# Splitting the SBUF working set into attention-phase and feed-forward-phase tile pools that reuse the same space

A Trainium2 kernel in Tile, reviewed for correctness before it was run.

## The reference

~~~python
import math
import jax, jax.numpy as jnp
from jax import lax
import numpy as np
D_MODEL = 1024
BATCH = 1
SEQ = 512
DEPTH = 2
HEAD_DIM = 64
A_HEADS = 6
A_PAIRS = ((128, 1), (512, 4), (2048, 16))
B_HEADS = 4
B_QK_DIM = 32
B_V_DIM = 2 * B_QK_DIM
C_HEADS = 6
C_Q_LORA = 256
C_KV_LORA = 128
C_NOPE = 64
C_ROPE = 32
C_V = 64
ROPE_THETA = 10000.0
MIX_WIDTH = (A_HEADS + B_HEADS + C_HEADS) * HEAD_DIM
A_COLS = 3 * A_HEADS * HEAD_DIM
B_COLS = B_HEADS * (2 * 2 * B_QK_DIM + B_V_DIM)
C_COLS = C_Q_LORA + C_KV_LORA + C_ROPE
IN_COLS = A_COLS + B_COLS + C_COLS
NUM_BUCKETS = 32
MAX_DISTANCE = 2048
BIAS_HEADS = A_HEADS + B_HEADS
FF_DIM = -(-8 * D_MODEL // (3 * 256)) * 256
Q_BLOCK = 128
DEEPNORM_ALPHA = (2 * DEPTH) ** 0.25
DEEPNORM_BETA = (8 * DEPTH) ** -0.25
LN_EPS = 1e-5
LATENT_EPS = 1e-6
SUBLN_EPS = 1e-5
kernel_name = "hybrid_dilated_diff_mla_deepnorm"
def layer_norm(x, g, b):
    xf = x.astype(jnp.float32)
    mu = jnp.mean(xf, axis=-1, keepdims=True)
    var = jnp.mean(jnp.square(xf - mu), axis=-1, keepdims=True)
    return ((xf - mu) * lax.rsqrt(var + LN_EPS) * g + b).astype(x.dtype)
def rms_norm(x, g, eps):
    xf = x.astype(jnp.float32)
    return (xf * lax.rsqrt(jnp.mean(xf * xf, axis=-1, keepdims=True) + eps) * g).astype(x.dtype)
def t5_bucket(dist):
    max_exact = NUM_BUCKETS // 2
    d = jnp.maximum(dist, 0)
    df = jnp.maximum(d, 1).astype(jnp.float32)
    large = max_exact + (jnp.log(df / max_exact) / math.log(MAX_DISTANCE / max_exact)
                         * (NUM_BUCKETS - max_exact)).astype(jnp.int32)
    large = jnp.minimum(large, NUM_BUCKETS - 1)
    return jnp.where(d < max_exact, d, large)
def apply_rope(x):
    S, half = x.shape[1], x.shape[-1] // 2
    inv = ROPE_THETA ** (-jnp.arange(half, dtype=jnp.float32) / half)
    ang = jnp.arange(S, dtype=jnp.float32)[:, None] * inv[None, :]
    cos, sin = jnp.cos(ang)[None, :, None, :], jnp.sin(ang)[None, :, None, :]
    xf = x.astype(jnp.float32)
    x1, x2 = xf[..., :half], xf[..., half:]
    return jnp.concatenate([x1 * cos - x2 * sin, x2 * cos + x1 * sin], axis=-1).astype(x.dtype)
def dilated_pair(q, k, v, bias_tab, window, dil):
    Bn, S, H, Dh = q.shape
    blk = window // dil
    L = S // dil
    nb = -(-L // blk)
    pad = nb * blk - L
    def to_blocks(a):
        a = a.reshape(Bn, L, dil, H, Dh)
        a = jnp.pad(a, ((0, 0), (0, pad), (0, 0), (0, 0), (0, 0)))
        return a.reshape(Bn, nb, blk, dil, H, Dh)
    def with_prev(a):
        prev = jnp.pad(a, ((0, 0), (1, 0), (0, 0), (0, 0), (0, 0), (0, 0)))[:, :nb]
        return jnp.concatenate([prev, a], axis=2)
    qb = to_blocks(q)
    kb = with_prev(to_blocks(k))
    vb = with_prev(to_blocks(v))
    rel = jnp.arange(blk)[:, None] + blk - jnp.arange(2 * blk)[None, :]
    band = (rel >= 0) & (rel <= blk)
    not_first = (jnp.arange(nb)[:, None, None] > 0) | (jnp.arange(2 * blk)[None, None, :] >= blk)
    mask = band[None] & not_first
    bias = bias_tab[t5_bucket(rel * dil)].astype(jnp.float32).transpose(2, 0, 1)
    s = jnp.einsum('bnqrhd,bnkrhd->bnrhqk', qb, kb).astype(jnp.float32) * (Dh ** -0.5) + bias
    s = jnp.where(mask[None, :, None, None], s, -jnp.inf)
    lse = jax.nn.logsumexp(s, axis=-1)
    p = jnp.exp(s - lse[..., None]).astype(v.dtype)
    o = jnp.einsum('bnrhqk,bnkrhd->bnqrhd', p, vb)
    o = o.reshape(Bn, nb * blk, dil, H, Dh)[:, :L].reshape(Bn, S, H, Dh)
    lse = lse.transpose(0, 1, 4, 2, 3).reshape(Bn, nb * blk, dil, H)[:, :L].reshape(Bn, S, H)
    return o, lse
def dilated_mixture(q, k, v, bias_tab):
    outs, lses = [], []
    for window, dil in A_PAIRS:
        o, lse = dilated_pair(q, k, v, bias_tab, window, dil)
        outs.append(o)
        lses.append(lse)
    w = jax.nn.softmax(jnp.stack(lses, axis=0), axis=0)
    o = jnp.sum(w[..., None] * jnp.stack(outs, axis=0).astype(jnp.float32), axis=0)
    return o.astype(q.dtype)
def sweep_query_blocks(block_fn, n_pos):
    o = lax.map(block_fn, jnp.arange(n_pos // Q_BLOCK))
    o = jnp.moveaxis(o, 0, 1)
    return o.reshape((o.shape[0], n_pos) + o.shape[3:])
def diff_attention(q1, q2, k1, k2, v, lam, bias_tab):
    S = q1.shape[1]
    scale = q1.shape[-1] ** -0.5
    kpos = jnp.arange(S)
    def block(i):
        start = i * Q_BLOCK
        sl = lambda a: lax.dynamic_slice_in_dim(a, start, Q_BLOCK, axis=1)
        rel = (start + jnp.arange(Q_BLOCK))[:, None] - kpos[None, :]
        causal = rel >= 0
        bias = bias_tab[t5_bucket(rel)].astype(jnp.float32).transpose(2, 0, 1)
        def probs(q, k):
            s = jnp.einsum('bqhd,bkhd->bhqk', sl(q), k).astype(jnp.float32) * scale + bias
            return jax.nn.softmax(jnp.where(causal, s, -jnp.inf), axis=-1)
        a = probs(q1, k1) - lam * probs(q2, k2)
        return jnp.einsum('bhqk,bkhd->bqhd', a.astype(v.dtype), v)
    return sweep_query_blocks(block, S)
def causal_attention(q, k, v):
    S = q.shape[1]
    scale = q.shape[-1] ** -0.5
    kpos = jnp.arange(S)
    def block(i):
        start = i * Q_BLOCK
        qs = lax.dynamic_slice_in_dim(q, start, Q_BLOCK, axis=1)
        causal = (start + jnp.arange(Q_BLOCK))[:, None] >= kpos[None, :]
        s = jnp.einsum('bqhd,bkhd->bhqk', qs, k).astype(jnp.float32) * scale
        p = jax.nn.softmax(jnp.where(causal, s, -jnp.inf), axis=-1)
        return jnp.einsum('bhqk,bkhd->bqhd', p.astype(v.dtype), v)
    return sweep_query_blocks(block, S)
def hybrid_layer(x, layer_idx, rel_bias, w_in, q_norm_g, kv_norm_g, w_uq, w_ukv,
                 diff_lambda, subln_g, w_o, ln1_g, ln1_b, ln2_g, ln2_b, w_gate, w_up, w_down):
    Bn, S, _ = x.shape
    proj = x @ w_in
    a_in, b_in, c_in = jnp.split(proj, [A_COLS, A_COLS + B_COLS], axis=-1)
    a = a_in.reshape(Bn, S, 3, A_HEADS, HEAD_DIM)
    o_a = dilated_mixture(a[:, :, 0], a[:, :, 1], a[:, :, 2], rel_bias[:, :A_HEADS])
    qk_cols = B_HEADS * 2 * B_QK_DIM
    bq = b_in[..., :qk_cols].reshape(Bn, S, B_HEADS, 2, B_QK_DIM)
    bk = b_in[..., qk_cols:2 * qk_cols].reshape(Bn, S, B_HEADS, 2, B_QK_DIM)
    bv = b_in[..., 2 * qk_cols:].reshape(Bn, S, B_HEADS, B_V_DIM)
    lam_init = 0.8 - 0.6 * math.exp(-0.3 * layer_idx)
    lf = diff_lambda.astype(jnp.float32)
    lam = jnp.exp(jnp.sum(lf[0] * lf[1])) - jnp.exp(jnp.sum(lf[2] * lf[3])) + lam_init
    o_b = diff_attention(bq[..., 0, :], bq[..., 1, :], bk[..., 0, :], bk[..., 1, :], bv, lam,
                         rel_bias[:, A_HEADS:])
    o_b = (rms_norm(o_b, subln_g, SUBLN_EPS) * (1.0 - lam_init)).astype(x.dtype)
    c_q, c_kv, k_r = jnp.split(c_in, [C_Q_LORA, C_Q_LORA + C_KV_LORA], axis=-1)
    q = (rms_norm(c_q, q_norm_g, LATENT_EPS) @ w_uq).reshape(Bn, S, C_HEADS, C_NOPE + C_ROPE)
    kv = (rms_norm(c_kv, kv_norm_g, LATENT_EPS) @ w_ukv).reshape(Bn, S, C_HEADS, C_NOPE + C_V)
    q_c = jnp.concatenate([q[..., :C_NOPE], apply_rope(q[..., C_NOPE:])], axis=-1)
    k_rope = apply_rope(k_r[:, :, None, :])
    k_c = jnp.concatenate([kv[..., :C_NOPE],
                           jnp.broadcast_to(k_rope, (Bn, S, C_HEADS, C_ROPE))], axis=-1)
    o_c = causal_attention(q_c, k_c, kv[..., C_NOPE:])
    heads = jnp.concatenate([o_a.reshape(Bn, S, -1), o_b.reshape(Bn, S, -1),
                             o_c.reshape(Bn, S, -1)], axis=-1)
    h = layer_norm(DEEPNORM_ALPHA * x + heads @ w_o, ln1_g, ln1_b)
    ffn = (jax.nn.silu(h @ w_gate) * (h @ w_up)) @ w_down
    return layer_norm(DEEPNORM_ALPHA * h + ffn, ln2_g, ln2_b)
def setup_inputs(seed: int = 0) -> dict:
    key = jax.random.key(seed)
    ks = jax.random.split(key, 20)
    f32 = jnp.float32
    nrm = lambda k, shape, scale: jax.random.normal(k, shape, f32) * scale
    return {
        "x": nrm(ks[0], (BATCH, SEQ, D_MODEL), 1.0),
        "rel_bias": nrm(ks[1], (NUM_BUCKETS, BIAS_HEADS), 0.5),
        "w_in": nrm(ks[2], (DEPTH, D_MODEL, IN_COLS), D_MODEL ** -0.5),
        "q_norm_g": 1.0 + nrm(ks[3], (DEPTH, C_Q_LORA), 0.05),
        "kv_norm_g": 1.0 + nrm(ks[4], (DEPTH, C_KV_LORA), 0.05),
        "w_uq": nrm(ks[5], (DEPTH, C_Q_LORA, C_HEADS * (C_NOPE + C_ROPE)), C_Q_LORA ** -0.5),
        "w_ukv": nrm(ks[6], (DEPTH, C_KV_LORA, C_HEADS * (C_NOPE + C_V)), C_KV_LORA ** -0.5),
        "diff_lambda": nrm(ks[7], (DEPTH, 4, B_QK_DIM), 0.1),
        "subln_g": 1.0 + nrm(ks[8], (DEPTH, B_V_DIM), 0.05),
        "w_o": nrm(ks[9], (DEPTH, MIX_WIDTH, D_MODEL), MIX_WIDTH ** -0.5 * DEEPNORM_BETA),
        "ln1_g": 1.0 + nrm(ks[10], (DEPTH, D_MODEL), 0.05),
        "ln1_b": nrm(ks[11], (DEPTH, D_MODEL), 0.02),
        "ln2_g": 1.0 + nrm(ks[12], (DEPTH, D_MODEL), 0.05),
        "ln2_b": nrm(ks[13], (DEPTH, D_MODEL), 0.02),
        "w_gate": nrm(ks[14], (DEPTH, D_MODEL, FF_DIM), D_MODEL ** -0.5),
        "w_up": nrm(ks[15], (DEPTH, D_MODEL, FF_DIM), D_MODEL ** -0.5),
        "w_down": nrm(ks[16], (DEPTH, FF_DIM, D_MODEL), FF_DIM ** -0.5 * DEEPNORM_BETA),
    }
def reference(x, rel_bias, w_in, q_norm_g, kv_norm_g, w_uq, w_ukv, diff_lambda, subln_g, w_o,
              ln1_g, ln1_b, ln2_g, ln2_b, w_gate, w_up, w_down):
    for l in range(DEPTH):
        x = hybrid_layer(x, l, rel_bias, w_in[l], q_norm_g[l], kv_norm_g[l], w_uq[l], w_ukv[l],
                         diff_lambda[l], subln_g[l], w_o[l], ln1_g[l], ln1_b[l], ln2_g[l], ln2_b[l],
                         w_gate[l], w_up[l], w_down[l])
    return x
_drawn_inputs = setup_inputs
def setup_inputs(seed=0):
    import zlib
    import numpy as np
    out = dict(_drawn_inputs(seed))
    spreads = {}
    factors = {'q_norm_g': 8.0, 'kv_norm_g': 8.0, 'diff_lambda': 5.035, 'subln_g': 5.611}
    for name, (base, spread) in spreads.items():
        noise = np.random.default_rng([zlib.crc32(name.encode()), seed]).standard_normal(out[name].shape)
        drawn = base * np.exp(spread * noise) if base else spread * noise
        out[name] = __import__('jax').numpy.asarray(drawn.astype(out[name].dtype))
    for name, factor in factors.items():
        out[name] = (out[name] * factor).astype(out[name].dtype)
    return out
~~~

## The kernel before

This version passed the check below.

~~~python
import math
from contextlib import ExitStack
from functools import partial
import concourse.bass as bass
import concourse.tile as tile
from concourse import mybir
from concourse._compat import with_exitstack
F32 = mybir.dt.float32
F32R = mybir.dt.float32r
AF = mybir.ActivationFunctionType
ALU = mybir.AluOpType
PSUM = bass.MemoryType.PSUM
P = 128
S = 512
D = 1024
L = 2
NTB = S // P
FF = 2816
NFF = FF // P
ALPHA = (2 * L) ** 0.25
LN_EPS = 1e-5
LATENT_EPS = 1e-6
SUBLN_EPS = 1e-5
A_SCALE = 0.125
B_SCALE = 32 ** -0.5
C_SCALE = 96 ** -0.5
NEG = -3.0e38
WARM = 2
CHUNKS = {"wva": 768, "wa": 1024, "wvb": 1024, "wb": 1024, "wc": 832, "wu": 768, "woa": 768, "wo": 1024,
          "wgu": 1024, "wd": 1024}
STEPS = [("VA QA0 AH0 QA1 QA2 AH1 AH2 AH3 AH4 AH5 QB0 VB QB1 BH0 BH1 CI BN0 W0 CT BH2 W1 BH3 CV W2 BN1 "
          "CH0 CH1 CH2 CH3 CH4 W3 W4 CH5 W5 WC").split(),
         ("VA QA0 QA1 AH0 QA2 AH1 QB0 AH2 AH3 AH4 VB AH5 BH0 BH1 QB1 BH2 CI BN0 W0 W1 BH3 W2 CT CV BN1 "
          "CH0 CH1 CH2 CH3 CH4 W3 CH5 W4 W5 WC").split()]
BUFS = {"x": 4, "hd": 10, "v": 4, "vb": 4, "qk": 13, "e1": 3, "e2": 2, "e3": 2, "e4": 2, "m": 4, "pt": 5, "pu": 2, "bias": 4,
        "sm": 35, "sc": 35, "sr": 8, "st": 37}
PB = {"acc": 3, "pv": 1, "s": 2, "tp": 2}
ACTS = "qk qk qk e4 bias qk bias qk qk m qk e4 bias qk hd qk qk hd qk m e4 qk".split()
ENG = {"wva": "g", "wa": "g", "wvb": "v", "wb": "g", "wc": "v", "wu": "g", "woa": "g", "wo": "g", "wgu0": "v",
       "wgu1": "v", "hA": "v", "hB": "g", "hC": "g", "qC": "g", "latq": "s", "latkv": "s"}
EARLY = 4
WCB = "acc acc acc acc pv acc acc pv".split()
CUTS = [[576, 512, 704, 960], [512, 896, 576, 1024]]
PRIO = {"AH2": 70, "QB0": -30, "AH4": -60, "QA2": -120, "W3": 1000, "QB1": -100, "BH1": 1160, "CH2": 270,
        "AH5": 130, "AH0": -60, "QA0": 30, "VB": -70, "BH2": 30, "W1": 100, "BN1": -460, "QA1": 30, "AH1": 30,
        "BH3": 40, "CH4": -130, "W2": 60, "W0": -130, "CV": -300}
BANKS = [tag for tag, n in PB.items() for _ in range(n)]
@with_exitstack
def hybrid_decoder(ctx: ExitStack, tc: tile.TileContext, I, out):
    nc = tc.nc
    v, sc, gp, pe = nc.vector, nc.scalar, nc.gpsimd, nc.tensor
    const = ctx.enter_context(tc.tile_pool(name="const", bufs=1))
    wp = ctx.enter_context(tc.tile_pool(name="wp", bufs=1))
    sb = ctx.enter_context(tc.tile_pool(name="sb", bufs=1))
    ps = ctx.enter_context(tc.tile_pool(name="ps", bufs=1, space=PSUM))
    cnt = [0]
    def on(key):
        return {"v": v, "g": gp, "s": sc}[ENG.get(key, "v")]
    def nm(s):
        cnt[0] += 1
        return f"{s}_{cnt[0]}"
    def T(tag, shape, dt=F32):
        return sb.tile(shape, dt, tag=tag, name=nm(tag), bufs=BUFS[tag])
    def bank(tag):
        return ps.tile([P, 512], F32, tag="ps_" + tag, name=nm("ps" + tag), bufs=PB[tag])
    ident = const.tile([P, P], F32, name="ident")
    res = const.tile([P, NTB, D], F32, name="res")
    rope = const.tile([P, NTB, 64], F32, name="rope")
    pair = const.tile([P, 2], F32, name="pair")
    small = const.tile([P, L, 4], F32, name="small")
    mhalf = const.tile([P, 8], F32, name="mhalf")
    neglam = const.tile([P, L], F32, name="neglam")
    subg = const.tile([P, L], F32, name="subg")
    def parts(steps, l):
        n = {"VA": [("wva", i) for i in range(4)], "VB": [("wvb", i) for i in range(2)],
             "CI": [("wc", i) for i in range(4)], "CV": [("wu", i) for i in range(3)],
             "WC": [("wo", i) for i in range(2, 5)]}
        n.update({f"QA{p}": [("wa", 2 * p), ("wa", 2 * p + 1)] for p in range(3)})
        n.update({f"QB{p}": [("wb", 2 * p), ("wb", 2 * p + 1)] for p in range(2)})
        n.update({f"W{c}": [("woa", c)] for c in range(4)})
        n.update({f"W{c}": [("wo", c - 4)] for c in range(4, 6)})
        return [(name, l, i) for step in steps for name, i in n.get(step, ())]
    order = []
    for l in range(L):
        order += parts(STEPS[l], l)
        order += [("wgu", l, i) for i in range(2 * NFF)]
        order += [("wd", l, i) for i in range(NFF)]
    place = {key: n for n, key in enumerate(order)}
    ready, loads = {}, {}
    state = {"prepped": 0}
    DEPTH = 5
    def prep_one():
        n = state["prepped"]
        if n >= len(order):
            return
        state["prepped"] += 1
        name, l, i = order[n]
        w = CHUNKS[name]
        raw = wp.tile([P, 1024], F32, tag="raw", name=nm("raw"), bufs=2)
        loads[name, l, i] = nc.sync.dma_start(raw[:, :w], I[name][l, i])
        if name == "wva" and i < 2:
            hi, lo = ([T("qk", [P, 384], F32R) for _ in range(2)] for _ in range(2))
            for a in range(2):
                split(hi[a], lo[a], raw[:, a * 384:(a + 1) * 384])
            ready[n] = (hi, lo)
            return
        hi = wp.tile([P, 1024], F32R, tag="whi", name=nm("whi"), bufs=DEPTH)
        lo = wp.tile([P, 1024], F32R, tag="wlo", name=nm("wlo"), bufs=DEPTH)
        eng = on(f"wgu{i // 4}" if name == "wgu" else name) if n >= 6 else v
        scale = small[:, l, i:i + 1] if name == "wu" else None
        if scale is not None and eng is gp:
            v.tensor_scalar(raw[:, :w], raw[:, :w], scale, None, op0=ALU.mult)
            scale = None
        split(hi[:, :w], lo[:, :w], raw[:, :w], scale, eng)
        ready[n] = (hi, lo)
    def prep_until(key):
        while state["prepped"] <= place[key]:
            prep_one()
        return place[key]
    def chunks(*keys):
        first = min(place[k] for k in keys)
        while state["prepped"] < min(first + DEPTH, len(order)):
            prep_one()
        return [ready[place[k]] for k in keys]
    def split(hi, lo, src, scale=None, eng=v):
        if scale is None:
            sc.activation(hi, src, AF.Copy)
            eng.tensor_tensor(lo, src, hi.bitcast(F32), op=ALU.subtract)
        else:
            sc.activation(hi, src, AF.Copy, scale=scale)
            v.scalar_tensor_tensor(lo, src, scale, hi.bitcast(F32), op0=ALU.mult, op1=ALU.subtract)
    def mm3(o, a, b, first, last):
        (ah, al), (bh, bl) = a, b
        pe.matmul(o, ah, bh, start=first, stop=False)
        pe.matmul(o, ah, bl, start=False, stop=False)
        pe.matmul(o, al, bh, start=False, stop=last)
    X = {}
    def xt(k, lo, hi):
        return tuple(X[s][k // 4][:, k % 4, lo:hi] for s in ("h", "l"))
    def new_x():
        X["h"] = [T("x", [P, 4, S], F32R) for _ in range(2)]
        X["l"] = [T("x", [P, 4, S], F32R) for _ in range(2)]
    def project(o, key, lo=0, hi=S):
        (wh, wl), = chunks(key)
        for k in range(8):
            w = (wh[:, k * P:(k + 1) * P], wl[:, k * P:(k + 1) * P])
            mm3(o, w, xt(k, lo, hi), k == 0, k == 7)
    zero = T("m", [P, S])
    v.memset(zero, 0.0)
    warm = bank("s")
    for _ in range(WARM):
        pe.matmul(warm, zero[:, :P], zero, start=True, stop=True)
    new_x()
    first_v = [bank(t) for t in ("tp", "tp", "pv", "s")]
    for k in range(8):
        raw = T("hd", [P, S])
        nc.sync.dma_start(raw, I["xT"][k])
        split(X["h"][k // 4][:, k % 4, :], X["l"][k // 4][:, k % 4, :], raw)
        raw = T("qk", [P, 384])
        last_load = nc.sync.dma_start(raw, I["wva"][0, k // 2, :, (k % 2) * 384:(k % 2) * 384 + 384])
        if k % 2 == 0:
            ring = [wp.tile([P, 1024], F32R, tag=t, name=nm(t), bufs=DEPTH) for t in ("whi", "wlo")]
        w = tuple(a[:, (k % 2) * 384:(k % 2) * 384 + 384] for a in ring)
        split(*w, raw)
        for tb in range(NTB):
            mm3(first_v[tb][:, :384], xt(k, tb * P, tb * P + P), w, k == 0, k == 7)
    state["prepped"] = 4
    prep_until(("wa", 0, 1))
    nc.sync.dma_start(ident, I["ident"])
    nc.sync.dma_start(small, I["small"])
    nc.sync.dma_start(rope, I["rope"])
    nc.sync.dma_start(pair, I["pair"])
    v.memset(mhalf, -0.5)
    for l in range(L):
        lam_init = 0.8 - 0.6 * math.exp(-0.3 * l)
        t = T("m", [P, 2, 32])
        dl = T("m", [P, 128])
        nc.sync.dma_start(dl, I["lam"][l])
        dl = dl.rearrange("p (a b c) -> p a b c", a=2, b=2)
        v.tensor_tensor(t, dl[:, :, 0, :], dl[:, :, 1, :], op=ALU.mult)
        e = T("st", [P, 2])
        v.reduce_sum(e, t, axis=mybir.AxisListType.X)
        e2 = T("st", [P, 2])
        sc.activation(e2, e, AF.Exp)
        e3 = T("st", [P, 1])
        v.tensor_tensor(e3, e2[:, 1:2], e2[:, 0:1], op=ALU.subtract)
        v.tensor_scalar(neglam[:, l:l + 1], e3, -lam_init, None, op0=ALU.add)
        v.tensor_scalar(subg[:, l:l + 1], small[:, l, 3:4], 1.0 - lam_init, None, op0=ALU.mult)
    def softmax_block(q, k, bias, i):
        w = (i + 1) * P
        s = bank("s")
        if isinstance(q, tuple):
            mm3(s[:, :w], tuple(a[:, i * P:(i + 1) * P] for a in q), tuple(a[:, :w] for a in k), True, True)
        else:
            for n, kn in enumerate(k):
                pe.matmul(s[:, :w], q[:, i * P:(i + 1) * P], kn[:, :w], start=n == 0, stop=n == len(k) - 1)
        e = T(f"e{i + 1}", [P, w])
        m, den, rden = (T("sm", [P, 1]) for _ in range(3))
        v.tensor_tensor_reduce(out=e, in0=s[:, :w], in1=bias[:, S - w:], op0=ALU.add, op1=ALU.min,
                               scale=-1.0, scalar=-NEG, accum_out=m)
        sc.activation(e, e, AF.Exp, bias=m, scale=-1.0, accum_out=den)
        v.reciprocal(rden, den)
        return e, rden
    def softmax_map(q, k, bias):
        es = []
        for i in range(NTB):
            e, rden = softmax_block(q, k, bias, i)
            gp.tensor_scalar(e, e, rden, 1.0, op0=ALU.mult, op1=ALU.mult)
            es.append(e)
        return es
    def transposed(es):
        at = {0: (0, 0), 1: (1, 0), 3: (1, 384), 2: (2, 0)}
        width = (512, 512, 256)
        banks = []
        for n in range(3):
            b = bank("tp")
            for j in range(NTB):
                if at[j][0] == n:
                    for i in range(j, NTB):
                        c = at[j][1] + (i - j) * P
                        pe.transpose(b[:, c:c + P], es[i][:, j * P:(j + 1) * P], ident)
            hi, lo = (T("pt" if n < 2 else "pu", [P, width[n]], F32R) for _ in range(2))
            split(hi, lo, b[:, :width[n]])
            banks.append((hi, lo))
        return [tuple(a[:, at[j][1]:at[j][1] + S - j * P] for a in banks[at[j][0]]) for j in range(NTB)]
    def value_tile(acc, n=6, tag="v"):
        t = T(tag, [P, n // 2, 256], F32R)
        src = acc[:, :64 * n].rearrange("p (a s d) -> p a s d", s=2, d=64)
        halves = t.rearrange("p a (s d) -> p a s d", d=64)
        split(halves[:, :, 0::3, :], halves[:, :, 1:3, :], src)
        return t
    def value_tiles(n, chunk, width, blocks=range(NTB)):
        per = 8 // len(chunk)
        vt = []
        for tb in blocks:
            acc = bank("acc")
            for k in range(8):
                w = tuple(a[k % per] if isinstance(a, list) else a[:, (k % per) * width:(k % per + 1) * width]
                          for a in chunk[k // per])
                mm3(acc[:, :width], xt(k, tb * P, tb * P + P), w, k == 0, k == 7)
            vt.append(value_tile(acc, n, "vb" if n == 4 else "v"))
        return vt
    def qk_tile(key, scale):
        acc = bank("acc")
        project(acc, key)
        hi, lo = (T("qk", [P, S], F32R) for _ in range(2))
        split(hi, lo, acc, scale)
        return hi, lo
    def load(src, tag="bias"):
        b = T(tag, [P, S])
        nc.sync.dma_start(b, src)
        return b
    def heads_out(o, eng=v):
        hi, lo = (T("hd", [P, S], F32R) for _ in range(2))
        split(hi, lo, o, eng=eng)
        return hi, lo
    def layer_norm(tb, total, g, b, cut=512):
        r = res[:, tb, :]
        mean, var, rstd, shift = (T("st", [P, 1]) for _ in range(4))
        v.tensor_scalar(mean, total[:, 0:1], total[:, 1:2], -1.0 / D, op0=ALU.add, op1=ALU.mult)
        square = T("st", [P, 1])
        sc.activation(T("e4", [P, D], mybir.dt.bfloat16), r, AF.Square, bias=mean, accum_out=square)
        v.tensor_scalar(var, square, 1.0 / D, LN_EPS, op0=ALU.mult, op1=ALU.add)
        gp.tensor_tensor(rstd, var, mhalf[:, 0:1], op=ALU.pow)
        v.tensor_tensor(shift, mean, rstd, op=ALU.mult)
        c = r[:, 512:]
        sc.activation(c, c, AF.Identity, bias=shift, scale=rstd)
        c = r[:, :512]
        v.scalar_tensor_tensor(c, c, mean, g[0], op0=ALU.add, op1=ALU.mult)
        v.scalar_tensor_tensor(c, c, rstd, b[0], op0=ALU.mult, op1=ALU.add)
        for eng, lo, hi in ((gp, cut, D), (v, 512, cut)):
            if lo < hi:
                c = r[:, lo:hi]
                eng.tensor_tensor(c, c, g[1][:, lo - 512:hi - 512], op=ALU.mult)
                eng.tensor_tensor(c, c, b[1][:, lo - 512:hi - 512], op=ALU.add)
    def last_norm(tb, stats, g, b):
        mv, var, rstd = T("st", [P, 2]), T("st", [P, 1]), T("st", [P, 1])
        v.bn_aggr(mv, stats)
        v.tensor_scalar(var, mv[:, 1:2], LN_EPS, None, op0=ALU.add)
        gp.tensor_tensor(rstd, var, mhalf[:, 0:1], op=ALU.pow)
        halves = [res[:, tb, h * 512:(h + 1) * 512] for h in range(2)]
        for h in range(2):
            v.scalar_tensor_tensor(halves[h], halves[h], mv[:, 0:1], g[h], op0=ALU.subtract, op1=ALU.mult)
        c = halves[1][:, 256:]
        sc.activation(c, c, AF.Copy, scale=rstd)
        gp.tensor_tensor(c, c, b[1][:, 256:], op=ALU.add)
        v.scalar_tensor_tensor(halves[0], halves[0], rstd, b[0], op0=ALU.mult, op1=ALU.add)
        c = halves[1][:, :256]
        v.scalar_tensor_tensor(c, c, rstd, b[1][:, :256], op0=ALU.mult, op1=ALU.add)
    def to_x(tb, tag):
        for h in range(2):
            b = bank(tag)
            for a in range(4):
                c = h * 4 + a
                pe.transpose(b[:, a * P:(a + 1) * P], res[:, tb, c * P:(c + 1) * P], ident)
            src = b.rearrange("p (a t) -> p a t", a=4)
            split(X["h"][h][:, :, tb * P:(tb + 1) * P], X["l"][h][:, :, tb * P:(tb + 1) * P], src)
    def load_ln(l, which, tag):
        got = []
        for what in ("g", "b"):
            t = I["ln"]
            for h in range(2):
                row = ((l * 2 + which) * 2 + (what == "b")) * D + h * 512
                got.append(load(bass.AP(tensor=t.tensor, offset=t.offset + row, ap=[[0, P], [1, 512]]), tag))
        return got[:2], got[2:]
    for l in range(L):
        heads, vt, qk, memo = {}, {}, {}, {}
        def residual(lo, hi, tb, acc, first, total=None):
            r = res[:, tb, lo:hi]
            v.scalar_tensor_tensor(r, r, ALPHA if first else 1.0, acc, op0=ALU.mult, op1=ALU.add, accum_out=total)
        def output_share(c):
            (wh, wl), = chunks(("woa", l, c) if c < 4 else ("wo", l, c - 4))
            ks, n, lo = (range(0, 3), 256, c * 256) if c < 4 else (range(3, 5), 512, (c - 4) * 512)
            for tb in range(NTB):
                acc = bank("acc")[:, :n]
                for a, k in enumerate(ks):
                    w = (wh[:, a * n:(a + 1) * n], wl[:, a * n:(a + 1) * n])
                    mm3(acc, tuple(t[:, tb * P:(tb + 1) * P] for t in heads[k]), w, a == 0, k == ks[-1])
                residual(lo, lo + n, tb, acc, c < 4)
        def output_rest():
            wo = chunks(*[("wo", l, c) for c in range(2, 5)])
            g1 = load_ln(l, 0, "qk")
            new_x()
            accs = {}
            def part(u, ns):
                tb, half = divmod(u, 2)
                if u not in accs:
                    accs[u] = bank(WCB[u])
                for n in ns:
                    mm3(accs[u], tuple(a[:, tb * P:(tb + 1) * P] for a in heads[5 + n]),
                        tuple(a[:, half * 512:(half + 1) * 512] for a in wo[n]), n == 0, n == 2)
            for u in range(EARLY):
                part(u, (0, 1))
            for tb in range(NTB):
                total = T("st", [P, 2])
                for half in range(2):
                    u = 2 * tb + half
                    part(u, (2,) if u < EARLY else range(3))
                    residual(half * 512, half * 512 + 512, tb, accs[u], False, total[:, half:half + 1])
                layer_norm(tb, total, *g1, cut=CUTS[0][tb])
                to_x(tb, "tp")
        def values_a():
            vt["A"] = [value_tile(b) for b in first_v] if l == 0 else next_v
        def values_b():
            vt["B"] = value_tiles(4, chunks(*[("wvb", l, i) for i in range(2)]), 256)
            if l == 0:
                with tc.issue_after(loads[order[state["prepped"] - 1]].ins):
                    nc.sync.dma_start(res, I["x"].rearrange("(t p) d -> p t d", p=P))
        def queries(mixer, p):
            name, scale = ("wa", A_SCALE) if mixer == "A" else ("wb", B_SCALE)
            q, k = qk_tile((name, l, 2 * p), scale), qk_tile((name, l, 2 * p + 1), None)
            n, heights, stacks = {"A": (2, 64, ((0, 1), (0, 1), (1, 0))),
                                  "B": (4, 32, ((0, 1, 0, 1), (0, 0, 1, 1)))}[mixer]
            for m in range(n - 1, -1, -1):
                tiles = [T("qk", [P, S], F32R) for _ in stacks]
                for i, (t, which) in enumerate(zip(tiles, stacks)):
                    for g, w in enumerate(which):
                        nc.sync.dma_start(t[heights * g:heights * (g + 1)].bitcast(F32),
                                          (k if i else q)[w][heights * m:heights * (m + 1)].bitcast(F32))
                qk[mixer, p, m] = tiles
        def weighted(mixer, h, pT):
            p, s = h // 2, h % 2
            acc = bank("pv")
            for j in range(NTB):
                va = vt[mixer][j][:, p, 128 * s:128 * s + 128]
                for n, part in enumerate(pT[j]):
                    pe.matmul(acc[:, j * P:], va, part, start=j + n == 0, stop=j + n == NTB)
            if s:
                memo[mixer, p] = T("hd", [P, S])
            o = memo[mixer, p]
            mine, other = slice(64 * s, 64 * s + 64), slice(64 - 64 * s, 128 - 64 * s)
            sc.activation(o[mine], acc[other], AF.Copy)
            v.tensor_tensor(o[mine], o[mine], acc[mine], op=ALU.add)
            return o
        def head_a(h):
            p, s = h // 2, h % 2
            if h == 1:
                memo["lnc"] = load(I["lnc"], "m")
            q, *k = qk["A", p, s]
            b = load(I["bias"][h])
            gp.tensor_tensor(b, b, memo["lnc"], op=ALU.add)
            es = softmax_map(q, k, b)
            o = weighted("A", h, transposed(es))
            if s == 0:
                heads[p] = heads_out(o, on("hA"))
        def head_b(h):
            p, s = h // 2, h % 2
            b = load(I["bias"][6 + h])
            es = []
            for i in range(NTB):
                (q1, *k1), (q2, *k2) = qk["B", p, 2 * s], qk["B", p, 2 * s + 1]
                e, r1 = softmax_block(q1, k1, b, i)
                e2, r2 = softmax_block(q2, k2, b, i)
                gp.tensor_scalar(e2, e2, r2, neglam[:, l:l + 1], op0=ALU.mult, op1=ALU.mult)
                v.scalar_tensor_tensor(e, e, r1, e2, op0=ALU.mult, op1=ALU.add)
                es.append(e)
            weighted("B", h, transposed(es))
        def norm_b(p):
            o, sq = memo["B", p], T("hd", [P, S])
            sc.activation(sq, o, AF.Square)
            ss = bank("pv")
            for i in range(NTB):
                pe.matmul(ss[:, 2 * i:2 * i + 2], sq[:, i * P:(i + 1) * P], pair, start=True, stop=True)
            ms, rstd = T("st", [P, 8]), T("st", [P, 8])
            v.tensor_scalar(ms, ss[:, 0:8], 1.0 / 64.0, SUBLN_EPS, op0=ALU.mult, op1=ALU.add)
            gp.tensor_tensor(rstd, ms, mhalf, op=ALU.pow)
            wide = T("hd", [P, S])
            v.tensor_copy(wide.rearrange("p (a d) -> p a d", d=64), rstd.unsqueeze(2).to_broadcast([P, 8, 64]))
            b = bank("pv")
            for i in range(NTB):
                pe.transpose(b[:, i * P:(i + 1) * P], wide[:, i * P:(i + 1) * P], ident)
            v.scalar_tensor_tensor(o, o, subg[:, l:l + 1], b, op0=ALU.mult, op1=ALU.mult)
            heads[3 + p] = heads_out(o, on("hB"))
        def latents():
            wc = chunks(*[("wc", l, i) for i in range(4)])
            memo["c"] = []
            for tb in range(NTB):
                acc = bank("acc")
                for k in range(8):
                    w = tuple(a[:, (k % 2) * 416:(k % 2) * 416 + 416] for a in wc[k // 2])
                    mm3(acc[:, :416], xt(k, tb * P, tb * P + P), w, k == 0, k == 7)
                junk, c = T("m", [P, 384]), T("m", [P, 512])
                ss, ep, rstd = (T("sc", [P, 2]) for _ in range(3))
                for n, (lo, hi) in enumerate(((0, 256), (256, 384))):
                    sc.activation(junk[:, lo:hi], acc[:, lo:hi], AF.Square, accum_out=ss[:, n:n + 1])
                    v.tensor_scalar(ep[:, n:n + 1], ss[:, n:n + 1], 1.0 / (hi - lo), LATENT_EPS,
                                    op0=ALU.mult, op1=ALU.add)
                gp.tensor_tensor(rstd, ep, mhalf[:, 0:2], op=ALU.pow)
                for n, (lo, hi) in enumerate(((0, 256), (256, 384))):
                    if on(("latq", "latkv")[n]) is sc:
                        sc.activation(c[:, lo:hi], acc[:, lo:hi], AF.Copy, scale=rstd[:, n:n + 1])
                    else:
                        v.tensor_scalar(c[:, lo:hi], acc[:, lo:hi], rstd[:, n:n + 1], None, op0=ALU.mult)
                t1, t2 = T("sr", [P, 32]), T("sr", [P, 32])
                v.tensor_tensor(t1, acc[:, 384:416], rope[:, tb, 0:32], op=ALU.mult)
                v.tensor_tensor(t2[:, 0:16], acc[:, 400:416], rope[:, tb, 32:48], op=ALU.mult)
                v.tensor_tensor(t2[:, 16:32], acc[:, 384:400], rope[:, tb, 48:64], op=ALU.mult)
                for r in range(4):
                    gp.tensor_tensor(c[:, 384 + 32 * r:416 + 32 * r], t1, t2, op=ALU.add)
                memo["c"].append(c)
        def latents_t():
            cT = [T("x", [P, 4, S], F32R) for _ in range(2)]
            for tb, c in enumerate(memo["c"]):
                b = bank("acc")
                for a in range(4):
                    pe.transpose(b[:, a * P:(a + 1) * P], c[:, a * P:(a + 1) * P], ident)
                split(*(t[:, :, tb * P:(tb + 1) * P] for t in cT), b.rearrange("p (a t) -> p a t", a=4))
            memo["cT"] = cT
        def values_c():
            memo["wu"] = chunks(*[("wu", l, i) for i in range(3)])
            memo["mask"] = load(I["cmask"])
            memo["cs"] = [load(I["cs"][:, s, :]) for s in range(2)]
            vt["C"] = []
            for tb in range(NTB):
                acc = bank("acc")
                mm3(acc[:, :384], tuple(a[:, 2, tb * P:tb * P + P] for a in memo["cT"]),
                    tuple(a[:, 384:768] for a in memo["wu"][2]), True, True)
                vt["C"].append(value_tile(acc))
        def head_c(h):
            p, s = h // 2, h % 2
            cT, wu = memo["cT"], memo["wu"]
            if s:
                memo["kn"] = bank("acc")
                mm3(memo["kn"], tuple(a[:, p * P:(p + 1) * P] for a in wu[2]), tuple(a[:, 2, :] for a in cT),
                    True, True)
            n, r = slice(64 * s, 64 * s + 64), slice(64 - 64 * s, 128 - 64 * s)
            if p == 0:
                memo["k", s] = tuple(T("qk", [P, S], F32R) for _ in range(2))
                for a, k in enumerate(memo["k", s]):
                    gp.tensor_scalar(k[r], cT[a][r, 3, :], 1.0, 1.0, op0=ALU.mult, op1=ALU.mult)
            k = memo["k", s]
            split(k[0][n], k[1][n], memo["kn"][n])
            qp = bank("acc")
            for a in range(2):
                mm3(qp, tuple(t[:, h * P:(h + 1) * P] for t in wu[a]), tuple(t[:, a, :] for t in cT), a == 0, a == 1)
            qf = T("m", [P, S])
            v.tensor_tensor(qf, qp, memo["cs"][s], op=ALU.mult)
            q = tuple(T("qk", [P, S], F32R) for _ in range(2))
            split(*q, qf, eng=on("qC"))
            if h == 4:
                last_head(q, k)
                return
            es = softmax_map(q, k, memo["mask"])
            o = weighted("C", h, transposed(es))
            if h == 5:
                heads[7] = tuple(T("hd", [P, S], F32R) for _ in range(2))
                split(*(a[64:] for a in heads[7]), o[64:], eng=gp)
            elif s == 0:
                heads[5 + p] = heads_out(o, on("hC"))
        def last_head(q, k):
            acc, o = bank("pv"), memo["C", 2]
            for i in range(NTB):
                e, rden = softmax_block(q, k, memo["mask"], i)
                gp.tensor_scalar(e, e, rden, 1.0, op0=ALU.mult, op1=ALU.mult)
                w, t = (i + 1) * P, slice(i * P, (i + 1) * P)
                b = bank("tp")
                for j in range(i + 1):
                    pe.transpose(b[:, j * P:(j + 1) * P], e[:, j * P:(j + 1) * P], ident)
                parts = tuple(T("pt", [P, w], F32R) for _ in range(2))
                split(*parts, b[:, :w])
                for j in range(i + 1):
                    for n, part in enumerate(parts):
                        pe.matmul(acc[:, t], vt["C"][j][:, 2, :128], part[:, j * P:(j + 1) * P],
                                  start=j + n == 0, stop=j + n == i + 1)
                sc.activation(o[:64, t], acc[64:, t], AF.Copy)
                v.tensor_tensor(o[:64, t], o[:64, t], acc[:64, t], op=ALU.add)
                split(*(a[:64, t] for a in heads[7]), o[:64, t])
        steps = {"VA": values_a, "VB": values_b, "CI": latents, "CT": latents_t, "CV": values_c, "WC": output_rest}
        steps.update({f"QA{p}": partial(queries, "A", p) for p in range(3)})
        steps.update({f"QB{p}": partial(queries, "B", p) for p in range(2)})
        steps.update({f"AH{h}": partial(head_a, h ^ 1) for h in range(6)})
        steps.update({f"BH{h}": partial(head_b, h ^ 1) for h in range(4)})
        steps.update({f"CH{h}": partial(head_c, h ^ 1) for h in range(6)})
        steps.update({f"BN{p}": partial(norm_b, p) for p in range(2)})
        steps.update({f"W{c}": partial(output_share, c) for c in range(6)})
        for step in STEPS[l]:
            tc.cur_priority -= PRIO.get(step, 0)
            steps[step]()
            tc.cur_priority += PRIO.get(step, 0)
        act = []
        tags = ACTS
        def swiglu(m, gps, ups):
            s = T("m", [P, S])
            sc.activation(s, gps, AF.Silu)
            a = T(tags[m], [P, S])
            v.tensor_tensor(a, ups, s, op=ALU.mult)
            act.append(a)
        first = [bank(t) for t in BANKS[:4]]
        for lo in (0, 256):
            for n in range(4):
                project(first[n][:, lo:lo + 256], ("wgu", l, n), lo, lo + 256)
        for m in range(2):
            swiglu(m, first[2 * m], first[2 * m + 1])
        for m in range(2, NFF):
            gps, ups = bank("acc"), bank("acc")
            project(gps, ("wgu", l, 2 * m))
            project(ups, ("wgu", l, 2 * m + 1))
            swiglu(m, gps, ups)
        LAST = 3 if l + 1 < L else 5
        banks = [bank(t) for t in BANKS]
        def act_split(k):
            hi, lo = (T("hd", [P, S], F32R) for _ in range(2))
            split(hi, lo, act[k])
            return hi, lo
        def down(k, a, w, tb, half, first, last):
            mm3(banks[2 * tb + half], tuple(x[:, tb * P:(tb + 1) * P] for x in a),
                tuple(x[:, half * 512:(half + 1) * 512] for x in w), first, last)
        for k in range(NFF - LAST):
            w, = chunks(("wd", l, k))
            a = act_split(k)
            for tb in range(NTB):
                for half in range(2):
                    down(k, a, w, tb, half, k == 0, False)
        ks = range(NFF - LAST, NFF)
        ws = chunks(*[("wd", l, k) for k in ks])
        acts = [act_split(k) for k in ks]
        g2 = load_ln(l, 1, "pt")
        if l + 1 < L:
            wva = [ready[prep_until(("wva", l + 1, i))] for i in range(4)]
            next_v = []
        for tb in range(NTB):
            total = T("st", [P, 2])
            final = l + 1 == L and tb == NTB - 1
            stats = T("st", [P, 2, 6]) if final else None
            for half in range(2):
                for n, k in enumerate(ks):
                    down(k, acts[n], ws[n], tb, half, False, n == LAST - 1)
                r = res[:, tb, half * 512:(half + 1) * 512]
                v.scalar_tensor_tensor(r, r, ALPHA, banks[2 * tb + half], op0=ALU.mult, op1=ALU.add,
                                       accum_out=total[:, half:half + 1])
                if final:
                    v.bn_stats(stats[:, half, :], r)
            if final:
                last_norm(tb, stats, *g2)
            else:
                layer_norm(tb, total, *g2, cut=CUTS[1][tb])
            if l + 1 < L:
                if tb == 0:
                    new_x()
                to_x(tb, "acc")
                next_v += value_tiles(6, wva, 384, [tb])
            else:
                for half in range(2):
                    c = slice(half * 512, (half + 1) * 512)
                    nc.sync.dma_start(out[tb * P:(tb + 1) * P, c], res[:, tb, c])
def _bucket(dist):
    import numpy as np
    d = np.maximum(dist, 0)
    df = np.maximum(d, 1).astype(np.float32)
    large = 16 + (np.log(df / np.float32(16)) / np.float32(math.log(128.0)) * np.float32(16)).astype(np.int32)
    return np.where(d < 16, d, np.minimum(large, 31))
def _layout(inp):
    import numpy as np
    f = {k: np.asarray(a) for k, a in inp.items()}
    out = {}
    x = f["x"].reshape(S, D)
    out["x"] = x
    out["xT"] = x.T.reshape(8, P, S)
    def cols(w, width):
        n = w.shape[2] // width
        return w.reshape(L, w.shape[1] // P, P, n, width).transpose(0, 3, 2, 1, 4).reshape(L, n, P, -1)
    def ksplit(w, n):
        return w.reshape(L, n, -1, P, w.shape[2]).transpose(0, 1, 3, 2, 4).reshape(L, n, P, -1)
    w_in = f["w_in"]
    qa = cols(w_in[:, :, 0:384], P)
    ka = cols(w_in[:, :, 384:768], P)
    out["wa"] = np.stack([qa, ka], 2).reshape(L, 6, P, 1024)
    out["wva"] = ksplit(w_in[:, :, 768:1152], 4)
    qb = cols(w_in[:, :, 1152:1408], P)
    kb = cols(w_in[:, :, 1408:1664], P)
    out["wb"] = np.stack([qb, kb], 2).reshape(L, 4, P, 1024)
    out["wvb"] = ksplit(w_in[:, :, 1664:1920], 2)
    out["wc"] = ksplit(w_in[:, :, 1920:2336], 4)
    uq = f["w_uq"].reshape(L, 256, 6, 96)
    nope, r1, r2 = uq[..., :64], uq[..., 64:80], uq[..., 80:96]
    even = np.concatenate([nope, r1, r2, r2, r1], -1)
    odd = np.concatenate([r1, r2, r2, r1, nope], -1)
    heads = [even[:, :, h] if h % 2 == 0 else odd[:, :, h] for h in range(6)]
    uq = np.concatenate(heads, -1).reshape(L, 2, P, 768)
    ukv = f["w_ukv"].reshape(L, P, 6, 128)
    ukv = np.concatenate([ukv[..., :64].reshape(L, P, 384), ukv[..., 64:].reshape(L, P, 384)], -1)
    out["wu"] = np.concatenate([uq, ukv[:, None]], 1)
    wo = f["w_o"].reshape(L, 8, P, D)
    out["woa"] = wo[:, :3].reshape(L, 3, P, 4, 256).transpose(0, 3, 2, 1, 4).reshape(L, 4, P, 768)
    wob = wo[:, 3:5].reshape(L, 2, P, 2, 512).transpose(0, 3, 2, 1, 4).reshape(L, 2, P, D)
    out["wo"] = np.concatenate([wob, wo[:, 5:]], 1)
    out["wgu"] = np.stack([cols(f["w_gate"], P), cols(f["w_up"], P)], 2).reshape(L, 2 * NFF, P, 1024)
    out["wd"] = f["w_down"].reshape(L, NFF, P, D)
    out["ln"] = np.stack([np.stack([f["ln1_g"], f["ln1_b"]], 1), np.stack([f["ln2_g"], f["ln2_b"]], 1)], 1)
    small = np.empty((P, L, 4), f["x"].dtype)
    for l in range(L):
        small[:, l, 0:2] = f["q_norm_g"][l].reshape(2, P).T
        small[:, l, 2] = f["kv_norm_g"][l]
        small[:, l, 3] = np.tile(f["subln_g"][l], 2)
    out["small"] = small
    out["lam"] = np.broadcast_to(f["diff_lambda"].reshape(L, 1, 128), (L, P, 128))
    dist = np.arange(P)[:, None] + 384 - np.arange(S)[None, :]
    count = (dist <= 128).astype(np.int32) + (dist % 4 == 0) + (dist % 16 == 0)
    count = np.where(dist >= 0, count, 0)
    table = f["rel_bias"][_bucket(dist)]
    bias = np.empty((10, P, S), table.dtype)
    for h in range(10):
        keep = count > 0 if h < 6 else dist >= 0
        bias[h] = np.where(keep, table[:, :, h], np.float32(NEG))
    out["bias"] = bias
    out["lnc"] = np.log(np.maximum(count, 1)).astype(np.float32)
    out["cmask"] = np.where(dist >= 0, 0.0, NEG).astype(np.float32)
    inv = np.float32(10000.0) ** (-np.arange(16, dtype=np.float32) / np.float32(16))
    ang = (np.arange(S, dtype=np.float32)[:, None] * inv[None, :]).astype(np.float64)
    cos, sin = np.cos(ang), np.sin(ang)
    rope = np.concatenate([cos, cos, -sin, sin], 1).astype(np.float32)
    out["rope"] = rope.reshape(NTB, P, 64).transpose(1, 0, 2)
    rot = np.concatenate([cos, cos, -sin, sin], 1).T * C_SCALE
    flat = np.full((64, S), C_SCALE)
    out["cs"] = np.stack([np.concatenate([flat, rot]), np.concatenate([rot, flat])], 1).astype(np.float32)
    out["ident"] = np.eye(P, dtype=np.float32)
    out["pair"] = np.kron(np.eye(2), np.ones((64, 1))).astype(np.float32)
    return {k: np.ascontiguousarray(a) for k, a in out.items()}
def kernel(**inputs):
    import concourse.bacc as _bacc
    from concourse.bass_utils import run_bass_kernel_spmd as _run
    arrays = {f"in_{k}": a for k, a in _layout(inputs).items()}
    nc = _bacc.Bacc("TRN2", target_bir_lowering=False, num_devices=1)
    aps = {k[3:]: nc.dram_tensor(k, a.shape, mybir.dt.from_np(a.dtype), kind="ExternalInput").ap()
           for k, a in arrays.items()}
    out = nc.dram_tensor("out_0", (S, D), F32, kind="ExternalOutput").ap()
    with tile.TileContext(nc, schedule_with_timeline_sim=True) as tc:
        hybrid_decoder(tc, aps, out)
    r = _run(nc, [arrays], core_ids=[0])
    return r.results[0]["out_0"].reshape(1, S, D)
~~~

## The change

The change takes the attention tags and the feed-forward tags to be never live together, so each phase gets its own pool, opened with `scope` and released with `close`. The two phases then share one region of SBUF. The feed-forward part receives dedicated tags (`a`, `fm`, `fh`, `ln`, `wv`) instead of borrowing attention tags through `ACTS`. With `reuse_waits="tile"`, a new phase should wait only for the old tiles it overlaps. The next layer's value projection moves to the top of that layer, so that its `v` tiles live in the new attention pool, and a raised priority keeps it early.

~~~diff
--- before.py
+++ after.py
@@ -51,17 +51,27 @@
     v, sc, gp, pe = nc.vector, nc.scalar, nc.gpsimd, nc.tensor
     const = ctx.enter_context(tc.tile_pool(name="const", bufs=1))
     wp = ctx.enter_context(tc.tile_pool(name="wp", bufs=1))
     sb = ctx.enter_context(tc.tile_pool(name="sb", bufs=1))
+    now = {}
+    OF_A = ("hd", "v", "vb", "qk", "e1", "e2", "e3", "m", "pt", "pu", "bias", "sm", "sc", "sr")
+    FB = {"a": 22, "fm": 4, "fh": 10, "ln": 4, "wv": 8}
     ps = ctx.enter_context(tc.tile_pool(name="ps", bufs=1, space=PSUM))
     cnt = [0]
     def on(key):
         return {"v": v, "g": gp, "s": sc}[ENG.get(key, "v")]
     def nm(s):
         cnt[0] += 1
         return f"{s}_{cnt[0]}"
     def T(tag, shape, dt=F32):
-        return sb.tile(shape, dt, tag=tag, name=nm(tag), bufs=BUFS[tag])
+        if tag in FB:
+            return now["F"].tile(shape, dt, tag=tag, name=nm(tag), bufs=FB[tag])
+        return (now["A"] if tag in OF_A else sb).tile(shape, dt, tag=tag, name=nm(tag), bufs=BUFS[tag])
+    def scope(name):
+        now[name] = now["stack"] = tc.alloc_tile_pool(name=name + str(cnt[0]), bufs=1, reuse_waits="tile")
+    def close():
+        now["stack"].release()
+    scope("A")
     def bank(tag):
         return ps.tile([P, 512], F32, tag="ps_" + tag, name=nm("ps" + tag), bufs=PB[tag])
     ident = const.tile([P, P], F32, name="ident")
     res = const.tile([P, NTB, D], F32, name="res")
@@ -98,9 +108,9 @@
         w = CHUNKS[name]
         raw = wp.tile([P, 1024], F32, tag="raw", name=nm("raw"), bufs=2)
         loads[name, l, i] = nc.sync.dma_start(raw[:, :w], I[name][l, i])
         if name == "wva" and i < 2:
-            hi, lo = ([T("qk", [P, 384], F32R) for _ in range(2)] for _ in range(2))
+            hi, lo = ([T("wv", [P, 384], F32R) for _ in range(2)] for _ in range(2))
             for a in range(2):
                 split(hi[a], lo[a], raw[:, a * 384:(a + 1) * 384])
             ready[n] = (hi, lo)
             return
@@ -303,8 +313,15 @@
                 row = ((l * 2 + which) * 2 + (what == "b")) * D + h * 512
                 got.append(load(bass.AP(tensor=t.tensor, offset=t.offset + row, ap=[[0, P], [1, 512]]), tag))
         return got[:2], got[2:]
     for l in range(L):
+        if l:
+            close()
+            scope("A")
+            tc.cur_priority -= 400
+            for tb in range(NTB):
+                next_v += value_tiles(6, wva, 384, [tb])
+            tc.cur_priority += 400
         heads, vt, qk, memo = {}, {}, {}, {}
         def residual(lo, hi, tb, acc, first, total=None):
             r = res[:, tb, lo:hi]
             v.scalar_tensor_tensor(r, r, ALPHA if first else 1.0, acc, op0=ALU.mult, op1=ALU.add, accum_out=total)
@@ -516,14 +533,16 @@
         for step in STEPS[l]:
             tc.cur_priority -= PRIO.get(step, 0)
             steps[step]()
             tc.cur_priority += PRIO.get(step, 0)
+        close()
+        scope("F")
         act = []
         tags = ACTS
         def swiglu(m, gps, ups):
-            s = T("m", [P, S])
+            s = T("fm", [P, S])
             sc.activation(s, gps, AF.Silu)
-            a = T(tags[m], [P, S])
+            a = T("a", [P, S])
             v.tensor_tensor(a, ups, s, op=ALU.mult)
             act.append(a)
         first = [bank(t) for t in BANKS[:4]]
         for lo in (0, 256):
@@ -538,9 +557,9 @@
             swiglu(m, gps, ups)
         LAST = 3 if l + 1 < L else 5
         banks = [bank(t) for t in BANKS]
         def act_split(k):
-            hi, lo = (T("hd", [P, S], F32R) for _ in range(2))
+            hi, lo = (T("fh", [P, S], F32R) for _ in range(2))
             split(hi, lo, act[k])
             return hi, lo
         def down(k, a, w, tb, half, first, last):
             mm3(banks[2 * tb + half], tuple(x[:, tb * P:(tb + 1) * P] for x in a),
@@ -553,9 +572,9 @@
                     down(k, a, w, tb, half, k == 0, False)
         ks = range(NFF - LAST, NFF)
         ws = chunks(*[("wd", l, k) for k in ks])
         acts = [act_split(k) for k in ks]
-        g2 = load_ln(l, 1, "pt")
+        g2 = load_ln(l, 1, "ln")
         if l + 1 < L:
             wva = [ready[prep_until(("wva", l + 1, i))] for i in range(4)]
             next_v = []
         for tb in range(NTB):
@@ -577,13 +596,13 @@
             if l + 1 < L:
                 if tb == 0:
                     new_x()
                 to_x(tb, "acc")
-                next_v += value_tiles(6, wva, 384, [tb])
             else:
                 for half in range(2):
                     c = slice(half * 512, (half + 1) * 512)
                     nc.sync.dma_start(out[tb * P:(tb + 1) * P, c], res[:, tb, c])
+    close()
 def _bucket(dist):
     import numpy as np
     d = np.maximum(dist, 0)
     df = np.maximum(d, 1).astype(np.float32)
~~~

## The check

The check is the build for the chip, then a run in the instruction-level simulator with its race detector on. The run must end, and the outputs must be finite and agree with the reference within bounds. The ways it can end:

A. it passes
B. a data race: two accesses to the same memory (SBUF, PSUM or DRAM) that nothing orders, a PSUM bank conflict among them
C. a semaphore race: a wait that different increments can meet, or an increment or clear that is not ordered with a wait and can change what the wait sees
D. deadlock or hang: instructions wait on each other for ever, whether the build finds the cycle, the simulator stops, or the run times out
E. NaN or inf turns up in an output or on the way
F. wrong values: finite, but they differ from the reference by more than the check allows
G. a read of memory that was never written or still holds another tile's data, or an access out of bounds
H. the build refuses the kernel: no space, an operand or instruction that the hardware rules do not allow, or a check of the builder such as low-precision accumulation
I. the chip stops the program with an error

## The review, before the run

**Least trusted place: `wva` across the pool release.** In layer 0's feed-forward phase, `prep_one` puts the first two layer-1 value chunks in `T("wv", [P, 384], F32R)`, which belongs to pool F. At the top of layer 1 the code runs `close()`, then `scope("A")`, and only then `value_tiles(6, wva, 384, [tb])`. PE therefore reads F tiles after F was released in trace order. Three outcomes are possible:
- The builder may refuse an access to a released pool's tile.
- If late readers count, and A cannot open until all of F is free, a cycle forms. The `v` copy of tb 0 waits for the `wv` release. That release waits for the tb 3 matmuls, which need a fourth `acc` bank (`PB["acc"]` is 3), held until tb 0 is copied.
- If waits are per tile and late readers are tracked, only real overlaps matter.

**Overlap, assuming tags are laid out in creation order.**
- F: fm 0–8192, a –53248, fh –73728, wv –86016, ln –94208.
- Layer-1 A: v 0–12288, qk –38912, m –47104, bias –55296, e1/sm/e2/e3 –63072, pt –73312, pu –75360, hd –95840.
- `v` lands on `fm` and `a[0..1]`, long dead, so the `acc` cycle does not form.
- `wv` is overlapped only by `pu` and `hd`. Their first layer-1 writes are ScalarE copies of PE results from the first head.
- The value matmuls run 400 priority steps early, so they should precede those transposes on the in-order PE. That orders the reads before the overwrites even if the release missed them.
- The DMA-written tags (`m`, `bias`, stacked `qk`) do not touch `wv` in this layout.

**Other tiles crossing a release.**
- A to F: `res` is in const, X/`e4`/`st` are in `sb`, and weights are in `wp`. `heads`, `g1`, `memo` and `vt` are last used in the steps, and `WC` is the last step.
- The first `fm`/`a` writes need both column halves of X. Those follow `to_x(3)`, so every attention read is finished. No cycle.
- F to A: only the `wv` tiles cross. Chunks 2 and 3 of `wva` sit in `whi`/`wlo`.

**Tag routing.** The feed-forward code asks only for `fm`, `a`, `fh`, `ln`, `wv`, `st`, `e4` and `x`. `wv` is requested only while layer 0's F is open, because the startup sets `state["prepped"] = 4`. It is first reached by the look-ahead at `wd` 18.

**Slot counts.**
- `a`: 22 tiles for 22 blocks.
- `fh`: 10, against 2×5 held when `LAST` is 5.
- `ln`: 4.
- `wv`: 2 chunks × 4 = 8.
- `whi`/`wlo` at the layer end: wd 19–21 plus wva 2–3 make exactly 5, as before.

**PSUM.** `to_x` takes eight `acc` banks, then the values take four. Each `acc` bank is evacuated before reuse and no later one is held. The down-projection banks free in tb order as before.

**Space.** const ≈18080, wp 49152, `sb` ≈39232 and A ≈106176 sum to about 212640 bytes. The limit is about 212992, from the 208 KiB that the Trainium skill's SBUF page calls usable. Tight, but the same total as the passing version. F is smaller than A.

**Pool order.** A or F is always the newest pool. The final `close()` comes before the exit stack unwinds. Names differ because `cnt[0]` has advanced.

**Uninitialised reads and numerics.** `fm`, `a`, `fh`, `ln` and `wv` are written in full before they are read. No arithmetic changed; the value projection keeps its operands and only moves later.

**Open suspicion.** No line shown proves that a released pool's tile may still be read. Per-tile waits and the computed layout make a clean run more likely than any single failure.

Chances: A 0.45, B 0.08, C 0.01, D 0.14, E 0.01, F 0.03, G 0.11, H 0.16, I 0.01

Forecast: A

## The result

The version deadlocked.

~~~text
DeadlockException: Deadlock detected!
Tile whi_1388_6046 (needed by I-6048, InstActivation from kernel.py::137) is waiting for a slot of tag 'whi' of pool 'wp' (bufs=5); all of that tag's slots are held by whi_1324_5687, whi_1327_5693, whi_1379_6028, whi_1382_6034, whi_1385_6040.
Tile raw_1396_6085 (needed by I-6086, InstDMACopy from kernel.py::110) is waiting for a slot of tag 'raw' of pool 'wp' (bufs=2); all of that tag's slots are held by raw_1387_6044, raw_1390_6050.
Tile psacc_1375_5997 (needed by I-5998, InstMatmult from kernel.py::144) is waiting for a slot of tag 'ps_acc' of pool 'ps' (bufs=3); all of that tag's slots are held by psacc_1369_5913, psacc_1371_5941, psacc_1373_5969.
If the tiles on a line above must be live at the same time, raise bufs= for their tag or give some of them another tag.
  line 686, in kernel: with tile.TileContext(nc, schedule_with_timeline_sim=True) as tc:
~~~

## The repair

A later version passed the same check. Against the failing version:

~~~diff
--- before.py
+++ after.py
@@ -54,7 +54,7 @@
     sb = ctx.enter_context(tc.tile_pool(name="sb", bufs=1))
     now = {}
     OF_A = ("hd", "v", "vb", "qk", "e1", "e2", "e3", "m", "pt", "pu", "bias", "sm", "sc", "sr")
-    FB = {"a": 22, "fm": 4, "fh": 10, "ln": 4, "wv": 8}
+    FB = {"a": 22, "fm": 4, "fh": 10, "ln": 4}
     ps = ctx.enter_context(tc.tile_pool(name="ps", bufs=1, space=PSUM))
     cnt = [0]
     def on(key):
@@ -109,7 +109,7 @@
         raw = wp.tile([P, 1024], F32, tag="raw", name=nm("raw"), bufs=2)
         loads[name, l, i] = nc.sync.dma_start(raw[:, :w], I[name][l, i])
         if name == "wva" and i < 2:
-            hi, lo = ([T("wv", [P, 384], F32R) for _ in range(2)] for _ in range(2))
+            hi, lo = ([T("qk", [P, 384], F32R) for _ in range(2)] for _ in range(2))
             for a in range(2):
                 split(hi[a], lo[a], raw[:, a * 384:(a + 1) * 384])
             ready[n] = (hi, lo)
@@ -129,7 +129,8 @@
         return place[key]
     def chunks(*keys):
         first = min(place[k] for k in keys)
-        while state["prepped"] < min(first + DEPTH, len(order)):
+        limit = len(order) if keys[0][0] != "wd" or keys[0][1] + 1 == L else place["wva", keys[0][1] + 1, 0]
+        while state["prepped"] < min(first + DEPTH, limit):
             prep_one()
         return [ready[place[k]] for k in keys]
     def split(hi, lo, src, scale=None, eng=v):
@@ -318,6 +319,7 @@
             close()
             scope("A")
             tc.cur_priority -= 400
+            wva = [ready[prep_until(("wva", l, i))] for i in range(4)]
             for tb in range(NTB):
                 next_v += value_tiles(6, wva, 384, [tb])
             tc.cur_priority += 400
@@ -575,7 +577,6 @@
         acts = [act_split(k) for k in ks]
         g2 = load_ln(l, 1, "ln")
         if l + 1 < L:
-            wva = [ready[prep_until(("wva", l + 1, i))] for i in range(4)]
             next_v = []
         for tb in range(NTB):
             total = T("st", [P, 2])
~~~

## Which parts matter

Each of these was run through the same check:

- only the part of the repair at lines 112 to 112 (from `hi, lo = ([T("wv", [P, 384], F32R) for _ in range(2)] for _ in range(2`) of the failing version: was refused by the build ("AssertionError: assertion failed: !self.released /   line 133, in chunks: prep_one() /   line 112, in prep_one: hi, lo = ([T("qk", [P, 384], F32R) for _ in range(2)] for _ in range(2))")
- only the part of the repair at lines 132 to 132 (from `while state["prepped"] < min(first + DEPTH, len(order)):`) of the failing version: deadlocked, as before
- only the part of the repair at lines 321 to 321 (from `for tb in range(NTB):`) of the failing version: deadlocked, as before
- the repair without its part at lines 57 to 57 (from `FB = {"a": 22, "fm": 4, "fh": 10, "ln": 4, "wv": 8}`) of the failing version: passed the check
- the repair without its part at lines 132 to 132 (from `while state["prepped"] < min(first + DEPTH, len(order)):`) of the failing version: was refused by the build ("AssertionError: assertion failed: !self.released /   line 133, in chunks: prep_one() /   line 112, in prep_one: hi, lo = ([T("qk", [P, 384], F32R) for _ in range(2)] for _ in range(2))")
- the repair without its part at lines 578 to 578 (from `wva = [ready[prep_until(("wva", l + 1, i))] for i in range(4)]`) of the failing version: was refused by the build ("AssertionError: assertion failed: !self.released /   line 128, in prep_until: prep_one() /   line 112, in prep_one: hi, lo = ([T("qk", [P, 384], F32R) for _ in range(2)] for _ in range(2))")

## Why

The fault is a read of pool F after `close()` has released it, joined to a shortage of PSUM banks. In layer 0's feed-forward, `hi, lo = ([T("wv", [P, 384], F32R) for _ in range(2)] for _ in range(2))` puts layer 1's first two value chunks in F. At the top of layer 1 the code order is `close()`, `scope("A")`, then `next_v += value_tiles(6, wva, 384, [tb])` for four trips. Each trip reads the `wv` tiles in matmuls for k = 0 to 3. It then evacuates its bank into a `v` tile, which belongs to the new pool A.

The names in the message can be counted. One trip uses two names (`psacc`, `v`) and 28 numbers: two tiles, 24 matmuls and the two instructions of `split`. The holders psacc_1369_5913, 1371_5941 and 1373_5969 and the waiter 1375_5997 step by exactly 2 and 28. They are trips tb = 0, 1, 2 and 3, and I-5998 is the first matmul of tb 3.

The holders come first in code order, and the waiter is the last trip. `PB["acc"]` is 3, so tb 3 needs one of the earlier banks evacuated. That evacuation writes a `v` tile.

The message shows no `v` tile waiting for a slot of its tag, so by elimination the missing condition comes from reusing F's space. The two banks named just before 1369 belong to `to_x(3, "acc")` and are no longer held. Layer 0's last norm, and with it every use of `fm`, `a`, `fh` and `ln`, was therefore finished. The only F tiles still to be read are `wv`, by tb 3.

The cycle, so inferred, is this: the `v` copies wait for `wv` to be released, `wv` waits for tb 3's matmuls, and tb 3 waits for an `acc` bank held until a `v` copy runs.

The other two lines of the message follow from it. Counting on from 1376, `whi` 1379, 1382 and 1385 are `wa` chunks 0 to 2. The older two holders are `wva` 2 and 3, which tb 3 still has to read. `whi_1388` (`wa` 3) waits behind those five, so the raw tiles of `wa` 3 and 4 stay held and `raw_1396` waits.

The repair puts the two chunks in `qk`. It stops the `wd` look-ahead before the next layer's `wva`, and it calls `prep_until` for `wva` after `scope("A")`. No F tile is then read after F is released, so the cycle is cured and not hidden.

The runs of parts show that these changes depend on each other:
- The tag change alone was refused with `!self.released`.
- The repair without the look-ahead limit was refused the same way, in `chunks`.
- The repair without the deletion at line 578 was refused the same way, in `prep_until`.
- The look-ahead limit alone, and the added `prep_until` line alone, still deadlocked, because the chunks still went to `wv` in F.
- Dropping the `"wv": 8` entry is mere tidying: the repair without that part passed.

The evidence does not settle whether `v` really lies on `wv`'s bytes, or whether pool A waits for more of F than it overlaps. A fourth `acc` bank was not run.

## On a chip

The build stops, so no program reaches a chip. If these waits were emitted as they stand they could never be met, and the kernel would hang; the Trainium skill's page on debugging hangs lists unsatisfiable dependencies or semaphore waits as a cause. That harm is inferred from the code and that page, and no chip run is shown.

## The review in hindsight

The review found the very cycle, down to the fourth `acc` bank and the tb 3 matmuls, gave letter D 0.14 and forecast A. The step that went wrong is "`v` lands on `fm` and `a[0..1]`, long dead, so the `acc` cycle does not form."

That step took a memory layout "in creation order" and exact per-tile waits as given. No line of the kernel fixes where a tag lies in a pool. The waits were read off the argument `reuse_waits="tile"`. The review itself wrote "assuming tags are laid out in creation order" and then used the result to dismiss the cycle.

The PSUM paragraph repeated the conclusion as fact: "Each `acc` bank is evacuated before reuse and no later one is held." That holds only if an earlier trip's `v` copy can run before tb 3's matmuls.

The code alone gave enough to keep the cycle open. `close()` precedes the last reads of `wv`, the copies out of PSUM go into the pool that replaces F, and four trips share three banks. The statement that no shown line proves that a released pool's tile may still be read was sound. It deserved more weight than the computed offsets.

## What to carry to other kernels

When a working set is split into pools that reuse one space, list every tile that is still read after its pool is released, prefetched operands above all. If those late reads feed results that are written into the successor pool, count the PSUM banks between the two: here four trips on three banks closed a cycle. Do not discharge such a cycle with assumed addresses. Load the operand into a pool that is still open where its consumer is traced, and stop look-ahead code from requesting it earlier, since the runs above refused a tile taken from a released pool.
